# A change to a kernel

A Trainium2 kernel in Tile. Each change is traced through the code before it is run; then its result is given, and at the end why.

## The inputs

From the reference program:

~~~python
D_MODEL = 2048
BATCH = 1
SEQ = 256
DEPTH = 2
GRID_W = 64
HEAD_DIM = 128
N_MIX_HEADS = 12
N_KV_HEADS = 4
N_MEM_HEADS = 4
N_MEM = 256
NA_WIN_H = 8
NA_WIN_W = 16
Q_BLOCK = 128
D_FF = 4 * D_MODEL
ROPE_THETA = 10000.0
EPS = 1e-6
N_MIXERS = 2
N_A_LAYERS = (DEPTH + 1) // N_MIXERS
N_B_LAYERS = DEPTH // N_MIXERS
MIX_WIDTH = N_MIX_HEADS * HEAD_DIM
KV_WIDTH = N_KV_HEADS * HEAD_DIM
MEM_WIDTH = N_MEM_HEADS * HEAD_DIM
A_IN_WIDTH = 3 * MIX_WIDTH + MEM_WIDTH
B_IN_WIDTH = MIX_WIDTH + 2 * KV_WIDTH + MEM_WIDTH
CAT_WIDTH = MIX_WIDTH + MEM_WIDTH
kernel_name = "hybrid_natten_axialgqa_encoder"
_drawn_inputs = setup_inputs
def setup_inputs(seed: int = 0) -> dict:
    key = jax.random.key(seed)
    ks = jax.random.split(key, 16)
    f32 = jnp.float32
    def dense(k, shape, fan_in):
        return jax.random.normal(k, shape, f32) * (fan_in ** -0.5)
    def gain(k, shape):
        return 1.0 + 0.02 * jax.random.normal(k, shape, f32)
    return {
        "x": jax.random.normal(ks[0], (BATCH, SEQ, D_MODEL), f32),
        "mem": jax.random.normal(ks[1], (BATCH, N_MEM, D_MODEL), f32),
        "mem_norm": gain(ks[2], (D_MODEL,)),
        "attn_norm": gain(ks[3], (DEPTH, D_MODEL)),
        "mlp_norm": gain(ks[4], (DEPTH, D_MODEL)),
        "a_w_in": dense(ks[5], (N_A_LAYERS, D_MODEL, A_IN_WIDTH), D_MODEL),
        "a_rpb": 0.1 * jax.random.normal(ks[6], (N_A_LAYERS, N_MIX_HEADS, 2 * NA_WIN_H - 1, 2 * NA_WIN_W - 1), f32),
        "b_w_in": dense(ks[7], (N_B_LAYERS, D_MODEL, B_IN_WIDTH), D_MODEL),
        "b_q_norm": gain(ks[8], (N_B_LAYERS, HEAD_DIM)),
        "b_k_norm": gain(ks[9], (N_B_LAYERS, HEAD_DIM)),
        "w_mem_kv": dense(ks[10], (DEPTH, D_MODEL, 2 * MEM_WIDTH), D_MODEL),
        "w_o": dense(ks[11], (DEPTH, CAT_WIDTH, D_MODEL), CAT_WIDTH),
        "w_up": dense(ks[12], (DEPTH, D_MODEL, D_FF), D_MODEL),
        "w_down": dense(ks[13], (DEPTH, D_FF, D_MODEL), D_FF),
        "final_norm": gain(ks[14], (D_MODEL,)),
    }
def setup_inputs(seed=0):
    import zlib
    import numpy as np
    out = dict(_drawn_inputs(seed))
    spreads = {}
    factors = {'mem_norm': 8.0,
     'attn_norm': 7.34,
     'a_rpb': 3.061,
     'b_q_norm': 8.0,
     'b_k_norm': 8.0,
     'final_norm': 2.789}
    for name, (base, spread) in spreads.items():
        noise = np.random.default_rng([zlib.crc32(name.encode()), seed]).standard_normal(out[name].shape)
        drawn = base * np.exp(spread * noise) if base else spread * noise
        out[name] = __import__('jax').numpy.asarray(drawn.astype(out[name].dtype))
    for name, factor in factors.items():
        out[name] = (out[name] * factor).astype(out[name].dtype)
    return out
~~~

## The kernel

This version passes the check below. Parts that the changes do not touch are left out, as marked.

~~~python
import math
from contextlib import ExitStack, nullcontext
import numpy as np
import concourse.bass as bass
import concourse.tile as tile
from concourse import mybir
from concourse._compat import with_exitstack
F32 = mybir.dt.float32
F32R = mybir.dt.float32r
BF16 = mybir.dt.bfloat16
AF = mybir.ActivationFunctionType
ALU = mybir.AluOpType
AX = mybir.AxisListType
P = 128
D = 2048
SEQ = 256
NT = SEQ // P
KT = D // P
# ... lines 19 to 29 left out
CH = 2048
HALF = CH // 2
FIRST_CHUNKS = 3
UPS = DFF // P
LEAD = 4
RUNS = ((1, 2), *((0, 4), (1, 4)) * 7, (0, 2))
STEPPED = [sum(n for x, n in RUNS if x == q) for q in range(2)]
REST = (2, 0, 1, 3)
GUARDS = 2, 3
CROSSED = (3, 0)
CROSSED_NB = 2
CROSSED_AT = 192
VALUES_CROSSED = 0
VALUES_ORDER = 0, 1, 2, 6, 3, 7, 4, 5
# ... lines 44 to 56 stand in the diff
Z_AT = 96, 0
Z_LONGER = 96, 416
MASKED = -1e30
C_COS = 0
C_SIN = C_COS + NT * HD
C_QN = C_SIN + NT * HD
C_KN = C_QN + HD
C_END = C_KN + HD
XW = KT * SEQ
GAINS = 5 * KT
G_MEM, G_A0, G_A1, G_M0, G_M1 = range(5)
NEAR = 160
STEP = SEQ - NEAR
class Work:
    def __init__(self, kind, src, acts, first, begins, last, start, done):
        self.kind, self.src, self.acts = kind, src, acts
# ... lines 73 to 93 stand in the diff
    def part(self, n):
        return self.x[:, n * SEQ : (n + 1) * SEQ]
    def out(self, ps):
        return ps
class Far:
    def __init__(self, x, head):
        self.x, self.head = x, head
    def part(self, n):
# ... lines 102 to 104 left out
class Entered:
    def __init__(self, room):
        self.rest = room[:, STILL_AT // 4 :][:, : HALF - P]
        self.first = room[:, (STILL_AT + ENTRY_AT) // 4 + HALF - P :][:, :P]
    def __getitem__(self, key):
        s = key[1]
        return self.rest[:, s.start - P : s.stop - P] if s.start else self.first
class Grain:
    def __init__(self, run, after=None, load=None, pre=None, prep=None, ahead=(8, 5, 3), lift=None):
        self.run, self.after, self.stages = run, after, (load, lift, pre, prep)
        self.ahead = ahead[0], 8, *ahead[1:]
        self.kind, self.last_block, self.mixed = "M", False, None
@with_exitstack
def encoder_kernel(ctx: ExitStack, tc: tile.TileContext, t: dict, out: bass.AP):
    nc = tc.nc
    pools = {}
    def opened(name, side="left", space=None, bufs=1):
        kw = {"space": space} if space else {}
        manager = tc.tile_pool(name=name, bufs=bufs, side=side, reuse_waits="tile", **kw)
        pools[name] = manager, manager.__enter__()
        return pools[name][1]
    def closed(*names):
        for name in names:
            pools.pop(name)[0].__exit__(None, None, None)
    const = opened("const")
    keep = opened("keep")
    small = opened("small", bufs=3)
    dram = opened("dram", space=bass.MemoryType.DRAM)
    class at:
        pass
    def open_sums(layer=1, banks=4):
        at.banks = banks
# ... lines 137 to 139 left out
        at.ring = opened("ring")
        at.cat = opened("cat")
        for pool in (at.ring, at.cat):
            pool.tile([P, 64], F32, tag="pad", name="pad")
    def open_work():
        at.work = opened("work", side="right", bufs=2)
# ... lines 146 to 148 left out
    first = const.tile([P, GAINS + NT * D], F32, name="first")
    gains, mem0 = first[:, :GAINS], first[:, GAINS:]
    h = mem0.rearrange("p (a b) -> p a b", a=NT)
    raws = [at.ring.tile([P, CH], F32, tag="raw", bufs=3, name=f"raw{c}") for c in range(FIRST_CHUNKS)]
    def load_mem(j):
        s = slice(GAINS + j * 512 if j else 0, GAINS + (j + 1) * 512)
        nc.sync.dma_start(first[:, s], t["mem_rest"][j - 1] if j else t["mem_first"])
# ... lines 156 to 159 left out
            nc.sync.dma_start(raws[c][:, s], t["w_first"][c * 4 + q])
            if c == 0:
                load_mem(2 * q + 1)
    soon = {}
    for c, src in ((FIRST_CHUNKS, t["w_km0"][3]), (FIRST_CHUNKS + 1, t["w_vm0"][0])):
        soon[c] = at.work.tile([P, CH], F32, tag="l4", name="raw_l4")
# ... lines 166 to 173 stand in the diff
    nc.scalar.activation(warm, mhalf[:, :1], AF.Exp)
    idle = at.att.tile([P, P], F32, tag="att", bufs=at.banks, name="idle")
    for _ in range(10):
        nc.tensor.matmul(idle, ones, ones, start=True, stop=True)
    def gain(which, k):
        return gains[:, which * KT + k : which * KT + k + 1]
# ... lines 180 to 184 left out
    def halves_of(w):
        tiles = {}
# ... lines 187 to 194 left out
        def prep(hf):
            if hf == 0:
                n = plan.index(w)
                if n in soon:
                    tiles["raw"] = soon.pop(n)
# ... lines 200 to 210 left out
            elif w.behind and w.last_block and box["layer"]:
                tiles[hf] = new_half(w.kind)
                last = box["scaled", 2 * 4 + 1]
                past(lambda: split(*tiles[hf], src), (last, last))
# ... lines 215 to 222 left out
        def run(hf):
            if hf == 0:
                w.start(w)
            hi, lo = tiles.pop(hf)
            if w.kind == "S":
                s_products(w, hf * (KT // 2), KT // 2, hi, lo)
            else:
# ... lines 230 to 232 left out
                if w.behind and hf == 1:
                    for i in range(NT):
                        m_products(w, w.first + 2, 1, i, hi, lo, False, False)
                    def rest():
                        for i in range(NT):
                            box["late"] = m_products(w, w.first + 3, 1, i, hi[:, 512:], lo[:, 512:], False, True)
# ... lines 239 to 241 left out
                for i in range(NT):
                    box["late"] = m_products(w, w.first + 2 * hf, 2, i, hi, lo, w.begins and hf == 0,
                                             w.last and hf == 1)
        def after():
            if w.last and not (w.behind and not w.last_block):
                w.done(w)
            if w.early == "last":
# ... lines 249 to 256 left out
    def late_products(w, hf, hi, lo):
        if hf == 0:
            for i in range(NT):
                m_products(w, w.first, 1, i, hi, lo, False, False)
            with tc.issue_after(box["av"].ins):
                for i in range(NT):
                    box["between"] = m_products(w, w.first + 1, 1, i, hi[:, 512:], lo[:, 512:], False, False)
        else:
            with tc.issue_after(box["av"].ins):
                for i in range(NT):
                    last = m_products(w, w.first + 2, 1, i, hi, lo, False, False)
            with tc.issue_after(last.ins):
                box["rest_of"]()
            with tc.issue_after(box["late"].ins):
                for i in range(NT):
                    m_products(w, w.first + 3, 1, i, hi[:, 512:], lo[:, 512:], False, True)
# ... lines 273 to 275 left out
    def entered_half(src):
        hi = at.ring.tile([P, HALF + LONGER["hi"]], F32R, tag="hi", bufs=4, name="hi")[:, STILL_AT // 4 :][:, :HALF]
        lo = Entered(at.ring.tile([P, HALF + LONGER["lo"]], F32R, tag="lo", bufs=4, name="lo"))
        nc.scalar.activation(hi, src, AF.Copy)
        for dst, s in ((lo.first, slice(0, P)), (lo.rest, slice(P, HALF))):
# ... lines 281 to 293 left out
    def m_products(w, k0, nk, i, hi, lo, begins, ends, keep_order=False, part=(0, 512),
                   bank=None):
        acts = w.acts
        ps = w.ps[i if bank is None else bank][:, part[0] : part[1]]
        for j in range(nk):
            s = slice(j * 512 + part[0], j * 512 + part[1])
            ah, al = acts(k0 + j, i)
            st, sp = begins and j == 0, ends and j == nk - 1
            onto = {"skip_group_check": True} if bank else {}
            first = nc.tensor.matmul(ps, ah, hi[:, s], start=st, stop=False, **onto)
            if keep_order:
                pin(first)
            nc.tensor.matmul(ps, ah, lo[:, s], start=False, stop=False, **onto)
            final = nc.tensor.matmul(ps, al, hi[:, s], start=False, stop=sp, **onto)
# ... lines 308 to 314 stand in the diff
            parts = [(hi, slice(0, SEQ)), (hi, slice(SEQ, 512)), (lo, slice(0, SEQ))]
            if k == KT - 1:
                parts[:2] = parts[1::-1]
            elif j == 0 and isinstance(lo, Entered):
# ... lines 319 to 325 stand in the diff
        return ins
    def begin():
        box["memT"] = at.cat.tile([P, KT, 512], F32R, tag="cat", name="memT")
        tiles = {}
        for w in plan[:FIRST_CHUNKS]:
            w.start(w)
        for q in range(4):
# ... lines 333 to 339 left out
            for fn, n in ((memory, 4 * q), (memory, 4 * q + 1), (weights, 0), (memory, 4 * q + 2), (memory, 4 * q + 3),
                          (weights, 1), (weights, 2)):
                for ins in fn(n):
                    if q == 0:
                        pin(ins)
# ... lines 345 to 374 left out
    def add_s(src, acts, done, place=None):
# ... lines 376 to 379 left out
        plan.append(Work("S", src, acts, 0, True, True, start, done))
    def add_m(srcs, acts, done, banks=None):
        add_ms([(srcs, done)], acts, [(0, c) for c in range(len(srcs))], banks)
    def parts_of(name):
        return lambda k, i: tuple(box[name][:, k, b * SEQ + i * P : b * SEQ + (i + 1) * P] for b in range(2))
    def add_ms(blocks, acts, order, banks=None):
        ps = {}
        for n, (b, c) in enumerate(order):
# ... lines 388 to 394 left out
            last = all(o[0] != b for o in order[n + 1 :])
            plan.append(Work("M", blocks[b][0][c], acts, c * 4, begins, last, start, blocks[b][1]))
    def split(dst_hi, dst_lo, src):
        first = nc.scalar.activation(dst_hi, src, AF.Copy)
        return first, nc.vector.tensor_tensor(dst_lo, src, dst_hi.bitcast(F32), op=ALU.subtract)
# ... lines 400 to 406 left out
    def transposed(dst, src, ks, which):
        for a in range(0, len(ks), 2):
# ... lines 409 to 412 left out
            for b, k in enumerate(ks[a : a + 2]):
                last = split_pair(dst, pt[:, b, :], which, k)
        return last
    def split_pair(dst, src, which, k, by_quarters=False):
        g = gain(which, k)
        hi, lo = dst[:, k, :SEQ], dst[:, k, SEQ:]
# ... lines 419 to 421 left out
        first = nc.scalar.activation(hi, src, AF.Copy, scale=g)
        return first, nc.vector.scalar_tensor_tensor(lo, src, g, hi.bitcast(F32), op0=ALU.mult, op1=ALU.subtract)
# ... lines 424 to 430 left out
    def summed(ps, name, row, factor=1.0):
        s = at.work.tile([P, SEQ], F32, tag="sum_s", name=f"{name}_s")
        nc.vector.scalar_tensor_tensor(s, ps, factor, row, op0=ALU.mult, op1=ALU.mult)
# ... lines 434 to 447 left out
        return at.att.tile([P, NT, 512], F32, tag="two", bufs=1, name=name)
    def attend_near(qT, kT, bias):
# ... lines 450 to 458 left out
        room = at.work.tile([P, NT * SEQ], F32, tag="sc", bufs=3, name="sc")
        sc = room[:, : NT * NEAR].rearrange("p (t k) -> p t k", t=NT)
# ... lines 461 to 464 left out
        return room
    def attend(qT, kT, bias=None):
        kT = kT if bias is not None or isinstance(kT, Far) else Near(kT)
        if bias is not None:
            return attend_near(qT, kT, bias)
        sc_ps = at.att.tile([P, NT, SEQ], F32, tag="att", bufs=at.banks, name="sc_ps")
        for s in range(NT):
            i = NT - 1 - s
            qh, ql = qT[:, i * P : (i + 1) * P], qT[:, SEQ + i * P : SEQ + (i + 1) * P]
            kh, kl = kT.part(0), kT.part(1)
# ... lines 475 to 489 left out
    def far_blocks(src, room):
        blocks = room[0].rearrange("p (b t k j) -> p b t k j", b=4, t=NT, k=4)
        raw = room[1].rearrange("p (t a k j) -> p t a k j", t=NT, a=4, k=4)
# ... lines 493 to 501 left out
    def arrived(dst, raw, k0, which):
        for n in range(4):
            last = split_pair(dst, raw[:, :, :, n], which, k0 + n, by_quarters=True)
        return last
    def turned_near(room):
        blocks = at.work.tile([P, NT * SEQ], F32, tag="sc", bufs=3, name="sc_t")
        own = room[:, : NT * (NEAR + 32)].rearrange("p (k x) -> p k x", k=NT)[:, :, :P]
        nc.vector.transpose(blocks[:, :SEQ].rearrange("p (b k j) -> p k b j", b=4, k=NT),
                            own.rearrange("p k (i b) -> p k b i", b=4))
        nc.vector.transpose(blocks[:, SEQ : SEQ + 64].rearrange("p (k j) -> p k j", k=NT),
                            room[:, P : P + 64].rearrange("p (k j) -> p k j", k=NT))
# ... lines 513 to 536 left out
        hi, lo = (pT[:, n, 32:352] if len(pT.shape) == 3 else pT[:, n] for n in range(2))
        return pT, split(hi, lo, lo.bitcast(F32))
    def attend3(pT, v, head, cat):
# ... lines 540 to 542 left out
        ps = av[:, :SEQ].rearrange("p (a c) -> p a c", a=4) if by_quarters else av[:, :SEQ]
# ... lines 544 to 556 left out
        hi, lo, src = cat[:, head, :SEQ], cat[:, head, SEQ:], av[:, :SEQ]
        if near:
            src = at.work.tile([P, SEQ], F32, tag="sum_s", name="av_s")
            nc.scalar.activation(src, av[:, SEQ:], AF.Copy)
# ... lines 561 to 564 left out
        with tc.issue_after(box["behind"][0].ins) if box.get("behind") and head == NH - 1 else nullcontext():
            box["cat", head] = split(hi, lo, src)
    def attention(jobs, at, gap=1, steps=(0, 1, 3, 4), rest=0):
        def step(n, job, prev):
# ... lines 569 to 576 left out
            else:
                behind = box.pop("between", None)
                if box["layer"] == 0 and head == KT - 1:
                    behind = box["s_last"]
                with tc.issue_after(behind.ins) if behind else nullcontext():
# ... lines 582 to 589 left out
                    later(at + gap * j + steps[n] + more,
                          lambda n=n, job=jobs[j]: step(n, job, results.get((n - 1, job[4]))))
    ssq = [keep.tile([P, NT, 4], F32, name=f"ssq{i}") for i in range(4)]
    def get(name):
        return lambda: box[name]
# ... lines 595 to 602 stand in the diff
        return at.work.tile([P, 2, NT, 512], F32R, tag=tag, bufs=bufs, name=name)
    def head_of(v, hd):
        return lambda part, kt: v[:, part, kt, hd * HD : (hd + 1) * HD]
    def put_value(dst, ps, r):
        nc.scalar.activation(dst[:, 0], ps, AF.Copy, scale=r)
        nc.vector.scalar_tensor_tensor(dst[:, 1], ps, r, dst[:, 0].bitcast(F32), op0=ALU.mult, op1=ALU.subtract)
# ... lines 609 to 641 left out
    def mem_back():
        box["km"] = keys("km")
        box["vm"] = values("values", "vm", 1)
        def load():
            with tc.issue_after(box["load"].ins):
# ... lines 647 to 655 left out
    box["mem_col"] = keep.tile([P, NT], F32, name="mem_col")
    def mem_load():
        box["mem"] = keep.tile([P, KT * 512 + P], F32, tag="wide", name="mem_t")[:, : NT * D].rearrange("p (a b) -> p a b", a=NT)
# ... lines 659 to 679 left out
    def x_stats():
        ss = small.tile([P, NT], F32, tag="ss0", name="x_ss")
        for i in range(NT):
            for b in range(4):
                sq = at.work.tile([P, 512], F32, tag="b_y", name="sq")
                nc.scalar.activation(sq, h[:, i, b * 512 : (b + 1) * 512], AF.Square, accum_out=ssq[0][:, i, b : b + 1])
        nc.vector.tensor_reduce(ss, ssq[0], axis=AX.X, op=ALU.add)
        box["x_col"] = keep.tile([P, NT], F32, name="x_col")
# ... lines 688 to 690 left out
    def x_norm(j):
        if j == 0:
            box["nT"] = wide("nT0", 480)
# ... lines 694 to 697 left out
    FIRST = ("p3", 6, 0), ("p1", 0, 1), ("p2", 2, 2)
    SECOND = ("p7", 4, 0), ("p6", 5, 1), ("p4", 1, 2), ("p5", 3, 3)
    GH = 4
    def combined(behind):
        room = at.work.tile([P, 2, 8, P], F32, tag="l4", name="c_v")
        made = box["cat"][:, NH - 4 : NH, :].rearrange("p (n b) (m j) -> p n b m j", n=2, j=P)
        def summed(n):
            k, c, a = 4 * VALUES_CROSSED + 2 * n, room[:, n], made[:, n]
# ... lines 706 to 715 left out
    def crossed_values(g):
        crossed = VALUES_CROSSED
        plain = [c for c in range(4) if c != crossed]
        sums, own = {}, {}
        def begin(w):
            if "direct" not in sums:
                two, direct = ([at.acc.tile([P, 512], F32, tag="acc", name=n) for _ in range(NT)] for n in ("ps_x", "ps_m"))
# ... lines 723 to 725 left out
        def fold():
            z = own["s"][:, 0]
            for n in range(NT):
                nc.scalar.activation(z[:, 2 - 2 * n : 4 - 2 * n].rearrange("p a b -> p (a b)"), sums["two"][n], AF.Copy)
# ... lines 730 to 753 left out
        def half(hf):
            first, last = hf == 0, hf == 1
# ... lines 756 to 761 left out
            def run():
                k = 4 * crossed + 2 * hf
                made = [tuple(box["combined", hf][:, part, m] for part in range(2)) for m in range(4)]
                acts = parts_of("nT")
                acts = [acts(k, 1), acts(k + 1, 0), acts(k + 1, 1)] + made
                for products, (bh, bl) in ((FIRST, mine["b"]), (SECOND, mine["t"])):
                    for name, ai, bi in products:
                        ah, al = acts[ai]
                        s = slice(bi * SEQ, (bi + 1) * SEQ)
                        st = first and name in ("p1", "p7")
                        sp = last and name in ("p1", "p7", "p6", "p5")
                        ps = sums[name]
                        after = {"p6": "p1", "p5": "p7"}.get(name) if first else None
                        with tc.issue_after(mine[after].ins) if after else nullcontext():
# ... lines 776 to 778 left out
            g_ = Grain(run, fold if last else None, *([None, None] if hf else [load, pre]), prep)
            g_.ahead = 5, 8, 3, 3
            return g_
        plan.extend(half(hf) for hf in range(2))
# ... lines 783 to 790 left out
    def a_k_done(hd):
        def f(w):
# ... lines 793 to 797 left out
            attention([(box.pop(("q", hd)), k, b, head_of(box["v", hd // GH], hd % GH), hd, box["cat"])], 2 if hd in (3, 7) else 1)
# ... lines 799 to 801 left out
    def a_qm_done(hd):
        def f(w):
            if hd == 0:
                box["cat"] = at.cat.tile([P, KT, 512], F32R, tag="cat", name="cat0")
# ... lines 806 to 811 left out
                      steps=(0, 1, 3, 11 if hd == NMH - 1 else 4))
        return f
    for hd in range(NMH):
        add_s(t["w_aqm"][hd], get("nT"), a_qm_done(hd))
    for g in range(NH // GH):
        crossed_values(g)
# ... lines 818 to 825 stand in the diff
        s = small.tile([P, NT], F32, tag="ss0", name="ss_t")
        nc.vector.tensor_reduce(s, ssq[which][:, :, :n], axis=AX.X, op=ALU.add)
        v = keep.tile([P, NT], F32, tag=name, name=name)
        nc.vector.tensor_scalar(v, s, 1.0 / (n * 512), EPS, op0=ALU.mult, op1=ALU.add)
        return v
    def past(fn, ins=None):
        a, v = ins or box["ready"]
        with tc.issue_after(a.ins), tc.issue_after(v.ins):
            fn()
    def o_done(layer, nb):
        which = 2 * layer
        def guard():
# ... lines 838 to 844 stand in the diff
                nc.scalar.activation(y[:, i, :], h[:, i, D - 512 :], AF.Copy, scale=box["scale"][:, i : i + 1])
            box["begun"] = y
        def scaled(b):
            if b < 2:
                box["room", b] = at.side.tile([P, 2, 1024], F32, tag="b", bufs=3, name="h_t")
                y = box["room", b][:, 0]
            else:
                y = at.side.tile([P, 1024], F32, tag="T", bufs=2, name="h_s")
            for i in range(NT):
                box["scaled_by", i] = nc.scalar.activation(y[:, i * 512 : (i + 1) * 512],
                                                           h[:, i, b * 512 : (b + 1) * 512], AF.Copy,
                                                           scale=box["scale"][:, i : i + 1])
            box["raw", b] = far_blocks(lambda i: y[:, i * 512 : (i + 1) * 512], (box["room", b % 2][:, 1], y))
            box["still"] = y
        def landed(b):
            def put():
                arrived(box["hT"], box["raw", b], b * 4, (G_M0, G_M1)[layer])
# ... lines 862 to 865 left out
        def inv():
            v = mean_square(which, 4, "full")
            box["inv"] = keep.tile([P, NT], F32, tag="inv", name="inv")
            nc.vector.reciprocal(v, v)
            nc.vector.tensor_tensor(box["inv"], v, box["near"], op=ALU.mult)
            box["ninv"] = keep.tile([P, NT], F32, tag="ninv", name="ninv")
            nc.vector.tensor_scalar(box["ninv"], box["inv"], -1.0, None, op0=ALU.mult)
            box["per"] = v
        def f(w):
            if nb == 0:
                closed("work")
                at.side = opened("side", side="right")
            def add():
                for i in range(NT):
                    hs = h[:, i, nb * 512 : (nb + 1) * 512]
                    added = nc.vector.tensor_tensor(hs, w.ps[i], hs, op=ALU.add)
                if nb == 0:
# ... lines 883 to 889 stand in the diff
            elif nb < 3:
                add()
                squares()
            if nb == 2:
                later(1, guard)
                third, come = (4, (4, 5, 7)) if layer else (6, (7, 7, 8))
# ... lines 896 to 898 left out
            if nb == 3:
# ... lines 900 to 906 left out
                box["ready"] = arrived(box["hT"], raw, 12, (G_M0, G_M1)[layer])
# ... lines 908 to 911 left out
    def sums_ahead():
        pairs = [4 * c + 2 * hf for c in CROSSED for hf in range(2)]
        room = at.work.tile([P, 2, 8, P], F32, tag="l4", name="c_x")
        box["crossed"] = keep.tile([P, len(pairs), 2, 4, P], F32R, tag="wide", name="a_x")
        def together(n):
            k, c = pairs[n], room[:, n % 2, :4].rearrange("p (k b) j -> p k (b j)", k=2)
            both = box["cat"][:, k : k + 2, :].bitcast(F32)
            nc.scalar.activation(c, both[:, :, :SEQ], AF.Copy)
            nc.gpsimd.dma_start(c, both[:, :, SEQ:], accum_op=ALU.add)
        def summed(n):
            c, a = room[:, n % 2], box["crossed"][:, n]
# ... lines 923 to 930 left out
    def crossed_works(done):
        nb = CROSSED_NB
        plain = [c for c in (2, 3, 0, 1) if c not in CROSSED]
        sums, chunks, sums_of = {}, {}, {}
        def begin(w):
            if "direct" not in sums:
                direct = [at.att.tile([P, 512], F32, tag="att", bufs=at.banks, name="ps_m") for _ in range(NT)]
# ... lines 938 to 943 left out
        def fold():
            z = at.side.tile([P, 4, SEQ], F32, tag="T", bufs=2, name="z_x")
            hs = [h[:, i, nb * 512 : (nb + 1) * 512] for i in range(NT)]
            for n in range(2):
                nc.scalar.activation(z[:, 2 * n : 2 * n + 2].rearrange("p a b -> p (a b)"), sums["two"][:, n, :], AF.Copy)
# ... lines 949 to 954 left out
        def half(n, c, hf):
            own = {}
            last = n == 2 * len(CROSSED) - 1
# ... lines 958 to 962 left out
            def pre():
                b, s = blocks(), at.side.tile([P, 2, 4, SEQ], F32, tag="T", bufs=2, name="s_x")
                sums_of[c] = s
                for d, x, y in ((0, b[:, :, 3], b[:, :, 0]), (1, s[:, :, 0], b[:, :, 1]), (2, s[:, :, 1], b[:, :, 2]),
                                (3, b[:, :, 3], b[:, :, 1])):
                    with tc.issue_after(box["t_last"][1].ins) if "t_last" in box else nullcontext():
                        nc.vector.tensor_tensor(s[:, :, d], x, y, op=ALU.add)
            def prep():
# ... lines 971 to 975 left out
                room = at.side.tile([P, 2, HALF], F32R, tag="b", bufs=3, name="t_x")
                own["t"] = room[:, 0], room[:, 1]
                past(lambda: box.update(t_last=split(*own["t"], sums_of[c][:, hf].rearrange("p a b -> p (a b)"))),
                     box["weights"])
            def run():
# ... lines 981 to 983 left out
                made = [tuple(box["crossed"][:, n, part, m] for part in range(2)) for m in range(4)]
                acts = parts_of("cat")
                acts = [acts(k, 1), acts(k + 1, 0), acts(k + 1, 1)] + made
                for products, (bh, bl) in ((FIRST, own["b"]), (SECOND, own["t"])):
                    for name, ai, bi in products:
                        ah, al = acts[ai]
# ... lines 990 to 993 left out
                        with tc.issue_after(own[after].ins) if after else nullcontext():
# ... lines 995 to 997 left out
                        nc.tensor.matmul(ps, al, bh[:, s], start=False, stop=last, skip_group_check=True)
            def after():
                if last:
# ... lines 1001 to 1007 left out
    def add_o(layer):
        first, second, third, late = 3, 0, 1, 2
        for n in (0, 2):
            if n:
                order = [(b, c) for b in range(2) for c in range(4)]
            else:
                order = [(b, c) for b in range(2) for c in (first, second)]
# ... lines 1015 to 1024 left out
    def half_of_side(raw, hf, place=0):
        s = slice(place // 4, place // 4 + HALF)
        tiles = tuple(at.side.tile([P, HALF + 64], F32R, tag=n, bufs=2, name=n)[:, s] for n in ("uh", "ul"))
        box.setdefault("splits", []).append(split(*tiles, raw[:, hf * HALF : (hf + 1) * HALF]))
        return tiles
    def loaded(src, tag):
        raw = at.side.tile([P, CH], F32, tag=tag, bufs=3 if tag == "b" else 2, name=f"raw_{tag}")
        nc.sync.dma_start(raw, src)
        return raw
    def z_room(n, name, kind):
        return at.mlp.tile([P, CH + Z_LONGER[n] // 4], kind, tag=f"z{n}", name=name)
    def up_grains(layer, m):
        own = {}
        lead = m < LEAD
        def load():
            own["raw"] = loaded(t[f"w_up{layer}"][m], "U")
        def prep(hf):
# ... lines 1042 to 1047 left out
            if m in (LEAD, LEAD + 1):
                past(lambda: prepared(hf), box["both", m - LEAD])
# ... lines 1050 to 1053 left out
            with tc.issue_after(box["summed"].ins) if m == hf == 1 else nullcontext():
                prepared(hf)
        def prepared(hf):
            half = 2 * m + hf
            if lead and half in (2, 4, 5, 6, 7):
                if half < 5:
                    room = at.side.tile([P, 2, HALF], F32R, tag="b", bufs=3, name="u_b")
                    own[hf] = room[:, 0], room[:, 1]
                elif half > 5:
                    room = z_room(hf, "u_z", F32R)[:, Z_AT[hf] // 4 :]
                    own[hf] = room[:, :HALF], room[:, HALF:CH]
                else:
                    s = slice(U_AT // 4, U_AT // 4 + HALF)
                    own[hf] = tuple(at.mlp.tile([P, CH], F32R, tag=x, name=f"u_{x}")[:, s] for x in ("th", "tl"))
                box["splits"].append(split(*own[hf], own["raw"][:, hf * HALF : (hf + 1) * HALF]))
# ... lines 1069 to 1091 stand in the diff
                box.setdefault("rests", []).append((m, own["ps"], hi[:, HALF // 2 :], lo[:, HALF // 2 :]))
                if m == 2:
                    for other, ps, hi, lo in box.pop("rests"):
                        with tc.issue_after(last.ins):
                            last = products(ps, acts, KT * 3 // 4, KT // 4, hi, lo)
                        squared(layer, other, ps)
# ... lines 1098 to 1104 stand in the diff
        early = (8, 8, 6)
        return [Grain(lambda: run(0), None, load, None, lambda: prep(0), early if m < 2 else SOONER),
                Grain(lambda: run(1), after, None, None, lambda: prep(1), early if m == 0 else SOONER)]
    def squared(layer, m, ps):
        e = m % 2
        if e == 0:
            box["c"] = at.mlp.tile([P, 8, P], F32, tag="c", bufs=2, name="c")
# ... lines 1112 to 1118 left out
        if pair >= max(STEPPED):
            a = at.mlp.tile([P, 2, 4, P], F32R, tag="a", bufs=6, name="a_p")
            split(a[:, 0], a[:, 1], c[:, :4])
        else:
# ... lines 1123 to 1125 left out
            a = at.mlp.tile([P, 2, 7, P], F32R, tag="a", bufs=6, name="a_s")
# ... lines 1127 to 1129 left out
            if pair >= min(STEPPED):
                n = pair - min(STEPPED)
                if n == 0:
                    box["a_0"] = at.mlp.tile([P, max(STEPPED) - min(STEPPED), 2, P], F32R, tag="a", bufs=6, name="a_0")
# ... lines 1134 to 1145 left out
    def down_grains(layer, n, begins, ends, sooner):
        q, j = STEPS[n]
        own = {}
        def load():
            own["b"] = at.side.tile([P, 4, 512], F32, tag="b", bufs=3, name="b")
# ... lines 1151 to 1156 left out
        def lift():
            b, s = own["b"], at.side.tile([P, 4, 512], F32, tag="T", bufs=2, name="t")
            own["t"] = s
            nc.scalar.activation(s[:, 3, :], b[:, 3, :], AF.Copy)
            nc.gpsimd.dma_start(s[:, 3, :], b[:, 1, :], accum_op=ALU.add)
        def pre():
            b, s = own["b"], own["t"]
            with tc.issue_after(box["made", n - 1].ins) if n in (1, 2) else nullcontext():
# ... lines 1165 to 1167 left out
        def prep_first():
            own["first"] = tuple(at.mlp.tile([P, 3 * 512], F32R, tag=x, name=x) for x in ("bh", "bl"))
            with tc.issue_after((box["squared", 1] if n == 0 else box["summed_up", 1]).ins) if n < 2 else nullcontext():
                split(*own["first"], own["b"].rearrange("p a b -> p (a b)")[:, : 3 * 512])
        def prep_second():
            own["second"] = tuple(at.mlp.tile([P, CH], F32R, tag=x, name=x) for x in ("th", "tl"))
            with tc.issue_after(box["relu"].ins) if n == 0 else nullcontext():
                split(*own["second"], own["t"].rearrange("p a b -> p (a b)"))
        def run(which, products):
            if n == 0 and which == "first":
# ... lines 1178 to 1180 left out
            hi, lo = own.pop(which)
            a = box["a", j]
            for name, ai, bi in products:
# ... lines 1184 to 1187 left out
                ins = nc.tensor.matmul(ps, a[:, 0, ai, :], hi[:, s], start=entered, stop=False,
                                       skip_group_check=True)
                pin(ins)
                nc.tensor.matmul(ps, a[:, 0, ai, :], lo[:, s], start=False, stop=False, skip_group_check=True)
                nc.tensor.matmul(ps, a[:, 1, ai, :], hi[:, s], start=False, stop=ends, skip_group_check=True)
        def after(products):
            if ends:
                for name, _, _ in products:
# ... lines 1196 to 1204 left out
        first = Grain(lambda: run("first", FIRST), lambda: after(FIRST), load, behind(pre), behind(prep_first, 4 if n else 1),
                      (8 if n < 2 else 12, 8 if sooner else 5, 4 if n else 3), later_lift if n == 1 else behind(lift))
        if n == 1:
            first.ahead = first.ahead[0], 6, *first.ahead[2:]
        return [first,
                Grain(lambda: run("second", SECOND), after_second, None, None, behind(prep_second), SOONER)]
    def open_strassen(layer):
        closed(*[x for x in reversed(list(pools)) if x in ("ps_acc", "ps_att")])
        at.sums = opened("ps_sums", space=bass.MemoryType.PSUM)
        first = ["p3", "p5", "p1", "p2"]
        second = ["up"] + [x[0] for x in SECOND[:3]]
        box["ps"], box["unused"] = {}, set()
        for x in first + second if layer else second + first:
            box["ps"][x] = at.sums.tile([P, 512], F32, tag=x, name="ps_u" if x == "up" else x)
# ... lines 1219 to 1223 left out
            box["ps"][name] = at.sums.tile([P, 512], F32, tag=name, name="ps_u" if name == "up" else name)
# ... lines 1225 to 1229 left out
    def taken(q, name):
        ps, inv = box["ps"][name], box["inv"]
# ... lines 1232 to 1235 left out
        nc.scalar.activation(box["z"][q][:, SHARED.index(name), :], ps, AF.Copy)
    def seeded(q, name):
        ps = sum_of(name)
        if name in SHARED and q in box["z_set"]:
            nc.scalar.activation(ps, box["z"][q][:, SHARED.index(name), :], AF.Copy)
    DIRECT = {"p2": (1, 0), "p3": (1, 1), "p4": (0, 0)}
    SHARED = ("p1", "p5", "p6", "p7")
    def folded(q, gap):
# ... lines 1244 to 1247 left out
        def sent(i, b, z, factor):
            def f():
                nc.scalar.activation(z, z, AF.Copy, scale=factor[:, i : i + 1])
# ... lines 1251 to 1256 left out
    def plain_grains(layer, nb, at_chunk):
        last = layer == 1 and nb == REST[-1]
        parted = layer == 1 and nb == REST[-2]
        w = Work("M", None, left_of, 0, True, True, None, finish if last else down_done(layer, nb))
        nc_ = len(chunks_left(nb))
        own = {}
        def load(c):
            own[c] = loaded(t[f"w_plain{layer}"][at_chunk + c], "Ub"[(at_chunk + c) % 2])
        def prep(c, hf):
            if (at_chunk + c) % 2 == 0:
                own[c, hf] = half_of_side(own[c], hf, MOVING_AT)
            else:
                own[c, hf] = tuple(at.mlp.tile([P, HALF], F32R, tag="bt"[hf] + x, name=f"{x}_p") for x in "hl")
                box["rest"] = split(*own[c, hf], own[c][:, hf * HALF : (hf + 1) * HALF])
        PIECES = [(c, hf, ((UPS // 2 - min(STEPPED)) // 2 - nc_ + c) * 4 + hf * 2, 2) for c in range(nc_) for hf in range(2)]
        def begin():
# ... lines 1273 to 1275 left out
            w.ps = [at.acc.tile([P, 512], F32, tag="acc", name="ps_m") for _ in range(NT)]
            if last:
                w.ps.append(at.acc.tile([P, 512], F32, tag="acc", name="ps_m"))
        def run(n):
            if last:
                return
            c, hf, k0, nk = PIECES[n]
            if n == 0:
                begin()
            for i in range(1 if parted else NT):
                m_products(w, k0, nk, i, *own[c, hf], n == 0, n == len(PIECES) - 1)
        def second():
            for n, (c, hf, k0, nk) in enumerate(PIECES):
                m_products(w, k0, nk, 1, *own[c, hf], n == 0, n == len(PIECES) - 1, keep_order=True)
            tile_done(w, nb, 1)
        def after():
# ... lines 1292 to 1297 left out
            if not last:
# ... lines 1299 to 1301 left out
            def products(i, bank, *part):
                for n, (c, hf, k0, nk) in enumerate(PIECES):
                    m_products(w, k0, nk, i, *own[c, hf], n == 0 and i == 0, n == len(PIECES) - 1, keep_order=True,
                               part=part, bank=bank)
                return w
            w.done(products, [lambda i=i: tile_gf(REST[-2], i) for i in range(NT)], box["second"])
        return [Grain(lambda n=n: run(n), after if n == len(PIECES) - 1 else None,
                      (lambda c=c: load(c)) if hf == 0 else None, None, lambda c=c, hf=hf: prep(c, hf), SOON)
                for n, (c, hf, _, _) in enumerate(PIECES)]
    SOON, SOONER = (8, 5, 4), (8, 8, 4)
    STEPS = steps_of_runs()
    def add_mlp(layer):
        for m in range(LEAD):
            plan.extend(up_grains(layer, m))
        for n, (q, _) in enumerate(STEPS):
            begins = n == 0 or STEPS[n - 1][0] != q
            ends = n == len(STEPS) - 1 or STEPS[n + 1][0] != q
            up, down = up_grains(layer, LEAD + n), down_grains(layer, n, begins, ends, n >= len(STEPS) - 5)
            plan.extend((down[0], up[0], up[1], down[1]))
        c = 0
        for nb in REST:
            plan.extend(plain_grains(layer, nb, c))
            c += len(chunks_left(nb))
    def load_gf():
        box["gf"] = keep.tile([P, D], F32, tag="wide", name="gf")
# ... lines 1327 to 1334 left out
    def tile_gf(nb, i):
        s = slice(nb * 512, (nb + 1) * 512)
        if i:
            ins = nc.vector.scalar_tensor_tensor(h[:, i, s], h[:, i, s], box["per"][:, i : i + 1], box["gf"][:, s],
                                                 op0=ALU.mult, op1=ALU.mult)
        else:
            ins = nc.vector.tensor_tensor(h[:, i, s], h[:, i, s], box["gf"][:, s], op=ALU.mult)
        if nb in REST[2:]:
            pin(ins)
    def down_done(layer, nb):
        def f(w):
# ... lines 1346 to 1349 left out
            if (layer, nb) == (1, REST[0]):
                with tc.issue_after(box["splits"][-1][1].ins):
                    nc.vector.reciprocal(box["per"], box["inv"])
            for i in range(1 if (layer, nb) == (0, REST[-1]) else NT):
                sum_squares(2 * layer + 1, i, nb)
# ... lines 1355 to 1358 left out
            if n == 0:
                box["nT"] = wide("nT1", 480)
            def turn():
                both = at.side.tile([P, 2, 1024], F32, tag="T", bufs=2, name="n_t")
                room = both[:, 0], both[:, 1]
# ... lines 1364 to 1387 left out
    def share(i, src, width, factor=D ** -0.5):
        n = box["shares_of", i] = box["shares_of", i] + 1
        sq = at.side.tile([P, 512], BF16, tag="junk", bufs=1, name="sq")
# ... lines 1391 to 1419 left out
    def finish(products, others, second):
# ... lines 1421 to 1432 left out
        for ps, (_, a, b) in zip(sums, halves):
# ... lines 1434 to 1440 left out
        _, a, b = halves[0]
# ... lines 1442 to 1447 left out
        _, a, b = halves[1]
# ... lines 1449 to 1480 left out
        return at.work.tile([P, 1024], F32, tag="pT", bufs=3, name=name)
# ... lines 1482 to 1484 left out
        hi, lo = (dst[:, n].rearrange("p c k j -> p (c k j)") for n in range(2))
# ... lines 1486 to 1489 left out
        hi, lo = (dst[:, :, n * SEQ : (n + 1) * SEQ].rearrange("p k (c j) -> p k c j", j=32) for n in range(2))
# ... lines 1491 to 1617 left out
        for _ in range(n):
# ... lines 1619 to 1725 left out
~~~

## The check

Each version is built for the chip and then run in the instruction-level simulator with its race detector on. The run must end, and the outputs must be finite and agree with the reference within bounds. A version can fail by a data race, a semaphore race, a deadlock, NaN or inf, wrong values, a read of memory that it has not written, or a refusal by the build. The simulator fills memory that was never written with NaN and refuses most reads of bytes that still belong to an earlier tile. Tile gives a tile its slot at its first write; tiles of one tag take their slots in the order in which the code first writes them, while other ready work may be reordered; a deadlock over slots is found when the kernel is built.

## Change 1, to the kernel above

~~~diff
--- before.py
+++ after.py
@@ -44,13 +44,11 @@
 VALUES_AT = 192
 COMBINED_AT = 1, 3
 MOVING_AT = 160
-LAST_AT = 224
-LAST_COPY_AT = 32
 U_AT = 96
 STILL_AT = 64
 ENTRY_AT = 192
 LONGER = {"hi": 128, "lo": 128}
-COPY_AT = 416
+EDGE = 408
 FINAL = (512, 768), (768, 1536)
 XT_AT = 15
 MEM_AT = 6, 6, 7, 7, 8, 8, 9, 9
@@ -73,21 +71,6 @@
         self.first, self.begins, self.last, self.start, self.done = first, begins, last, start, done
         self.early = self.behind = self.last_block = self.held = False
         self.mixed = None
-class Shifted:
-    def __init__(self, room):
-        self.room = room
-    def __getitem__(self, key):
-        _, k, s = key
-        at = k * 512 + (s.start or 0)
-        if k == KT - 1:
-            at = k * 512 + (0 if s.start else SEQ + LAST_AT // 4)
-        return self.room[:, at : at + SEQ]
-class Plain:
-    def __init__(self, shifted, last):
-        self.shifted, self.last = shifted, last
-    def __getitem__(self, key):
-        _, k, s = key
-        return self.shifted[key] if s.start or k < KT - 1 else self.last
 class Near:
     def __init__(self, x):
         self.x = x
@@ -166,8 +149,7 @@
         for part in (slice(0, HALF), slice(HALF, CH)) if c == FIRST_CHUNKS else (slice(0, CH),):
             nc.sync.dma_start(soon[c][:, part], src[:, part])
     ident = const.tile([P, P], F32, name="ident")
-    ones = const.tile([P, P], F32, name="ones")
-    nc.gpsimd.memset(ones, 1.0)
+    ones = nc.const_aps.tensor(1.0, (P, P), F32)
     mhalf = const.tile([P, 8], F32, name="mhalf")
     nc.gpsimd.memset(mhalf, -0.5)
     warm = const.tile([P, 1], F32, name="warm")
@@ -308,7 +290,7 @@
         return final
     def s_products(w, k0, nk, hi, lo):
         box["s_last"] = products(w.ps, w.acts(), k0, nk, hi, lo)
-    def products(ps, acts, k0, nk, hi, lo, keep_order=False, first=None):
+    def products(ps, acts, k0, nk, hi, lo, keep_order=False, first=None, leave=None):
         for j in range(nk):
             k = k0 + j
             s = slice(j * P, (j + 1) * P)
@@ -319,7 +301,8 @@
                 parts = parts[2:] + parts[:2]
             for n, (x, part) in enumerate(parts):
                 x = first if n == j == 0 and first is not None else x[:, s]
-                ins = nc.tensor.matmul(ps, x, acts[:, k, part], start=k == n == 0,
+                moving = leave if leave is not None and k == KT - 1 and n == 2 else acts[:, k, part]
+                ins = nc.tensor.matmul(ps, x, moving, start=k == n == 0,
                                        stop=k == KT - 1 and n == 2)
                 if keep_order and n == 0:
                     pin(ins)
@@ -595,8 +578,6 @@
     def wide(name, at=0):
         room = keep.tile([P, KT * 512 + P], F32R, tag="wide", name=name)
         return room[:, at // 4 : at // 4 + KT * 512].rearrange("p (a b) -> p a b", b=512)
-    def shifted(name):
-        return Shifted(keep.tile([P, KT * 512 + P], F32R, tag="wide", name=name))
     def keys(name):
         return at.work.tile([P, NMH, 512], F32R, tag="keys", bufs=1, name=name)
     def values(tag, name, bufs=None):
@@ -818,8 +799,9 @@
         for hd in range(g * GH, (g + 1) * GH):
             add_s(t["w_aq"][hd], get("nT"), a_q_done(hd))
             add_s(t["w_ak"][hd], get("nT"), a_k_done(hd))
-    def sum_squares(which, i, nb):
-        sq = at.side.tile([P, 512], BF16, tag="junk", bufs=1, name="sq")
+    def sum_squares(which, i, nb, sq=None):
+        if sq is None:
+            sq = at.side.tile([P, 512], BF16, tag="junk", bufs=1, name="sq")
         nc.scalar.activation(sq, h[:, i, nb * 512 : (nb + 1) * 512], AF.Square,
                              accum_out=ssq[which][:, i, nb : nb + 1])
     def mean_square(which, n, name):
@@ -838,7 +820,7 @@
             box["near"] = mean_square(which, GUARDS[layer], "near")
             box["scale"] = keep.tile([P, NT], F32, tag="scale", name="scale")
             nc.gpsimd.tensor_tensor(box["scale"], box["near"], mhalf[:, :NT], op=ALU.pow)
-            box["hT"] = shifted(f"hT{layer}")
+            box["hT"] = wide(f"hT{layer}")
         def begun():
             y = at.side.tile([P, NT, 512], F32, tag="T", bufs=2, name="h_s")
             for i in range(NT):
@@ -883,7 +865,7 @@
                     box["added"] = added
             def squares():
                 for i in range(NT):
-                    sum_squares(which, i, nb)
+                    sum_squares(which, i, nb, box["z"][0][:, i, :] if nb == 3 else None)
             if layer == 0 and nb == CROSSED_NB:
                 w.fold()
                 squares()
@@ -1069,23 +1051,23 @@
             else:
                 own[hf] = half_of_side(own["raw"], hf)
             if not lead and hf == 0:
-                room = at.side.tile([P, 256], F32R, tag="junk", bufs=1, name="u_0")
-                own["first"] = room[:, COPY_AT // 4 :][:, :P]
+                if m == LEAD:
+                    room = at.side.tile([P, EDGE], F32R, tag="junk", bufs=1, name="u_0")
+                    box["exit"], box["entry"] = room[:, :SEQ], room[:, SEQ : SEQ + P]
+                    nc.scalar.activation(box["exit"], box["hT"][:, KT - 1, :SEQ].bitcast(F32), AF.Copy)
+                own["first"] = box["entry"]
                 nc.scalar.activation(own["first"], own["raw"][:, :P], AF.Copy)
         def run(hf):
             if m == hf == 0:
                 closed("cat", "ring")
                 at.mlp = opened("mlp")
-                last = at.mlp.tile([P, 14 * P], F32R, tag="a", bufs=6, name="hT_l")[:, LAST_COPY_AT // 4 :][:, :SEQ]
-                nc.scalar.activation(last, box["hT"][:, KT - 1, :SEQ].bitcast(F32), AF.Copy)
-                box["hT0"] = Plain(box["hT"], last)
             if hf == 0:
                 if lead:
                     pool, tag, bufs = (at.att, "att", at.banks) if m == 2 else (at.acc, "acc", None)
                     own["ps"] = pool.tile([P, 512], F32, tag=tag, bufs=bufs, name="ps_u")[:, :SEQ]
                 else:
                     own["ps"] = sum_of("up")[:, :SEQ]
-            acts = box["hT0" if lead else "hT"]
+            acts = box["hT"]
             if m < 3 and hf == 1:
                 hi, lo = own.pop(hf)
                 last = products(own["ps"], acts, KT // 2, KT // 4, hi, lo)
@@ -1098,7 +1080,8 @@
                 return
             with tc.issue_after(box["late"].ins) if m == hf == 0 else nullcontext():
                 products(own["ps"], acts, hf * (KT // 2), KT // 2, *own.pop(hf),
-                         keep_order=not lead, first=own.pop("first", None))
+                         keep_order=not lead, first=own.pop("first", None),
+                         leave=box["exit"] if m >= LEAD - 1 and hf == 1 else None)
         def after():
             if m > 2:
                 squared(layer, m, own["ps"])
~~~

### Trace

1. Hunks in order.
- Constants: `LAST_AT`, `LAST_COPY_AT` and `COPY_AT` go; `EDGE = 408` arrives.
- `Shifted` and `Plain` go, as does `shifted()`.
- `ones` becomes `nc.const_aps.tensor(1.0, (P, P), F32)`, without a tile or memset.
- `products` gains `leave`, a replacement moving operand.
- `sum_squares` gains an output argument; for `nb == 3` it writes `box["z"][0][:, i, :]`.
- `hT` becomes `wide(...)`, tag `wide`.
- `prepared`: one `junk` tile of [P, 408] per layer, holding `exit` (0:256) and `entry` (256:384). The entry is rewritten for each m >= 4.
- `run`: the copy in tag `a` goes, `acts` is always `box["hT"]`, and `leave=box["exit"]` applies for m >= 3 at hf 1.

2. Do the idle matmuls have a legal, written operand? The operand is an F32 constant view of 128 by 128, read by TensorE, whose output is a PSUM tile. The fp32 matmul keeps matching dtypes. The constant is written by the builder's setup rather than by this kernel. That setup is not printed; nothing in the printed lines shows 1.0 missing. The memset of `mhalf` on GpSimd does not depend on the removed one.

3. Does the plain `hT` keep every index legal? `split_pair` uses `dst[:, k, :SEQ]` and `dst[:, k, SEQ:]`. For k = 15 these are elements 7680..7935 and 7936..8191 of a room with 8320 elements. `products` reads `acts[:, k, part]` with parts 0:256 and 256:512. Writer and reader now use the same view, so the k = 15 special case disappears on both sides together.

4. Which product takes `leave`? For k = 15, `parts` starts as hi with 0:256, hi with 256:512, lo with 0:256. Then `parts[:2] = parts[1::-1]` swaps the first two. At n = 2 the weight is lo and the moving part is hi of the activations, 0:256. `exit` is a Copy of `box["hT"][:, 15, :256]`, width 256, F32R, already rounded data. The product is the same. At hf = 0, k stops at 7, so `leave` is None there and would not apply.

5. Is `exit` defined and written before m = 3, hf = 1 uses it? Call that grain g. `add_mlp` then gives down[0] of n = 0 at g+1, up[0] of m = 4 at g+2. Its `ahead` is `SOONER`, (8, 8, 4), turned into (8, 8, 8, 4), so prep comes four grains ahead, around g-2, which is m = 2, hf = 1. That precedes the run of g, in layer 1 as well, so no stale object from layer 0 is picked up. The source, k = 15 of `hT`, comes from `arrived(box["hT"], raw, 12, ...)` at the end of the o projection, earlier still. Defined and written.

6. Can the rewritten `entry` lose its content before it is read? Previously each m had its own tile; now ordering rests on code order. Grains per n are down, up0, up1, down, so up0 of m+1 lies exactly four after up0 of m. With prep four ahead, prep(m+1) and run(m) fall on about the same grain index. If prep came first, the matmul of m would take the weights of m+1.

7. The driver is left out, so the order inside one index must come from printed lines. `down_grains` for n = 0 has prep distance 3: grain g+1 minus 3, so around g-2. Its `prep_first` reads `box["squared", 1]`. Products for m = 0 and 1 are held in `rests`, and `squared(layer, other, ps)` for m = 1 is called inside the run of m = 2, hf = 1, which is also g-2. For layer 0 that key appears to be made by that call, so the passing kernel needs run(g-2) before that stage. The `behind` wrapper could defer it, but the single-buffered `bh`/`th` and two-slot `uh`/`ul` prepared four ahead fit the same order.

8. With run before prep: m = 4 writes entry around g-2 and reads at g+2; m = 5 writes after run(g+2), reads at g+6; a middle one, m = 20, writes after run of m = 19's up0. Each read is recorded before the next write, so the tracker makes ScalarE wait for the first matmul. `first` is read only at n == j == 0 of hf 0, since `own.pop("first", None)` empties it. Regions 0:256 and 256:384 are disjoint, so `exit` stays intact.

9. Does the long-lived junk tile deadlock with `sq`, bufs=1? `squares` for nb 0..2 allocate before g-2. `down_done` and `share` allocate later, with the plain grains, after the last up matmul. The remaining user, nb = 3, was moved off junk. All readers of the room precede the later `sq` in code.

10. Does the nb = 3 write suit `z[0]`? Elsewhere it is indexed `box["z"][q][:, SHARED.index(name), :]`, thus four planes of 512 F32; i = 0, 1 gives [P, 512], matching the input. ScalarE may write SBUF F32. The squares are dead data, and q = 0 starts only after the run `(1, 2)`, where `taken` rewrites the planes before `seeded` reads. Tag z0 held `u_z` for half 6 (m = 3, hf 0); the new write waits for those matmuls, which need no later square. Where `box["z"]` is made and when `squares` is called for nb = 3 are left out; this stays the least supported place.

11. Space: junk grows from 1024 to 408*4 = 1632 bytes, +608. `ones` frees 128*4 = 512. Net +96 bytes per partition. Tag `a` keeps 14*128*4 = 7168 bytes, since `a_s` has that size too. The printed lines cannot form the total; growth is small.

12. Does dropping the `hT_l` tile disturb tag `a`? One fewer tile in six slots only frees a slot sooner; the activation had no other named dependants besides `Plain`.

13. Weighing: no certain fault stands. The riskiest new access is the repeated write of `box["entry"]`, closed by run-before-prep as implied by `box["squared", 1]`, followed by the early `z[0]` write and the 96 bytes. The forecast is that the version ends with the same values and passes.

Verdict before the run: it passes the check (chance of passing: 73 in 100).

### Result

The version passed the check.

## Why change 1 passed

A near version deadlocked:

~~~text
DeadlockException: Deadlock detected!
Tile sq_5166 (needed by I-5167, InstActivation from kernel.py::804) is waiting for a slot of tag 'junk' of pool 'side' (bufs=1); all of that tag's slots are held by u_0_5064.
Tile bh_5400 (needed by I-5402, InstActivation from kernel.py::381) is waiting for a slot of tag 'bh' (without tag= or offset=, a tile's tag is its name) of pool 'mlp' (bufs=1); all of that tag's slots are held by bh_5287.
Tile b_5584 (needed by I-5585, InstDMACopy from kernel.py::1133) is waiting for a slot of tag 'b' (without tag= or offset=, a tile's tag is its name) of pool 'side' (bufs=3); all of that tag's slots are held by b_5260, b_5379, b_5479.
[cut]
~~~

From that version to this one:

~~~diff
--- before.py
+++ after.py
@@ -800,6 +800,7 @@
             add_s(t["w_aq"][hd], get("nT"), a_q_done(hd))
             add_s(t["w_ak"][hd], get("nT"), a_k_done(hd))
-    def sum_squares(which, i, nb):
-        sq = at.side.tile([P, 512], BF16, tag="junk", bufs=1, name="sq")
+    def sum_squares(which, i, nb, sq=None):
+        if sq is None:
+            sq = at.side.tile([P, 512], BF16, tag="junk", bufs=1, name="sq")
         nc.scalar.activation(sq, h[:, i, nb * 512 : (nb + 1) * 512], AF.Square,
                              accum_out=ssq[which][:, i, nb : nb + 1])
@@ -865,5 +866,5 @@
             def squares():
                 for i in range(NT):
-                    sum_squares(which, i, nb)
+                    sum_squares(which, i, nb, box["z"][0][:, i, :] if nb == 3 else None)
             if layer == 0 and nb == CROSSED_NB:
                 w.fold()
~~~

The fragile place is the single `junk` slot. `u_0` is now first written at the prep of m == LEAD. Its `exit` and `entry` are read by every later up grain, so the slot stays held until the last of them. Any `sq` of that tag first written in between must wait for those matmuls.

The near version shows this. There `sum_squares` always took a `junk` tile, and the message has `sq_5166` waiting for the slot held by `u_0_5064`. The cycle likely closes through `accum_out`: `inv()` needs all four blocks through `mean_square(which, 4, "full")`, and `taken` reads `box["inv"]` inside the MLP, whose later grains are also the readers of `u_0`. The waiting `bh` and `b` tiles are likely the pipeline stalled behind it.

This version gives the squares of block 3 `box["z"][0][:, i, :]` as output, so no `junk` tile is asked for while `u_0` lives. The square values are scratch; only the sums matter.

In the kernel before the change every `u_0` served one up grain and was free after its first matmul, so `sq` waited briefly. The rule, one slot per live tile at bufs=1, comes from the message and the given slot rules. That deadlock is found at build and yields no program.

The trace in hindsight. Step 9 decided it: it asked exactly about the long-lived tile against `sq` and closed on nb = 3 having "moved off junk". Recounted: `EDGE` is 408 elements, 1632 bytes against 1024, so +608; `ones` frees 512; net +96. The prep of m = 4 falls right after the run of g-2, and up0 grains lie four apart.

Steps 6 to 8 inferred run before prep from `box["squared", 1]`, with the driver left out. Step 9 leaned on unprinted scheduling of the squares and `share`, and step 10 on the unprinted making of `box["z"]`. The pass settles these doubts for the simulator, along with the constant view in step 2 and the space in step 11; it settles nothing about the chip.

To carry over. When a change turns a short-lived tile of a bufs=1 tag into one read throughout a phase, find every other tile of that tag first written in that phase, and check whether the long tile's last reader depends on it.
